# A change to a kernel

A Trainium2 kernel in raw Bass. Each change is traced through the code before it is run; then its result is given, and at the end why.

## The inputs

From the reference program:

~~~python
D_MODEL = 1024
BATCH = 1
SEQ = 512
DEPTH = 2
MLA_HEADS = 6
MLA_Q_RANK = 384
MLA_KV_RANK = 256
MLA_NOPE = 64
MLA_ROPE = 32
MLA_QK = MLA_NOPE + MLA_ROPE
MLA_V = 64
DIFF_HEADS = 4
DIFF_QK = 64
DIFF_V = 2 * DIFF_QK
GQA_HEADS = 6
GQA_KV_HEADS = 2
GQA_GROUP = GQA_HEADS // GQA_KV_HEADS
GQA_DIM = 64
GRID_W = 64
Q_BLOCK = 128
ROPE_THETA = 10000.0
EPS = 1e-6
FFN_HIDDEN = -(-(8 * D_MODEL) // (3 * 256)) * 256
IN_SIZES = [
    MLA_Q_RANK, MLA_KV_RANK, MLA_ROPE,
    DIFF_HEADS * 2 * DIFF_QK, DIFF_HEADS * 2 * DIFF_QK, DIFF_HEADS * DIFF_V,
    GQA_HEADS * GQA_DIM, GQA_KV_HEADS * GQA_DIM, GQA_KV_HEADS * GQA_DIM,
]
IN_WIDTH = sum(IN_SIZES)
IN_OFFSETS = [int(v) for v in np.cumsum(IN_SIZES)[:-1]]
MIX_WIDTH = MLA_HEADS * MLA_V + DIFF_HEADS * DIFF_V + GQA_HEADS * GQA_DIM
DEPTH_2 = 1
CTX_LEN = 256
CHUNK = 64
GLA_HEADS = 4
GLA_DK = D_MODEL // 2
GLA_DV = D_MODEL
GLA_DK_HEAD = GLA_DK // GLA_HEADS
GLA_DV_HEAD = GLA_DV // GLA_HEADS
GLA_RANK = 16
def setup_inputs(seed=0):
    out = dict(first_inputs(seed))
    for name, value in second_inputs(seed + 1).items():
        if name != "x":
            out[name + "_2"] = value
    return out
def setup_inputs(seed=0):
    import zlib
    import numpy as np
    out = dict(_drawn_inputs(seed))
    spreads = {}
    factors = {'mla_q_norm': 8.0,
     'mla_kv_norm': 5.486,
     'mla_q_gain': 8.0,
     'mla_k_gain': 8.0,
     'gqa_q_gain': 8.0,
     'gqa_k_gain': 8.0,
     'mlstm_conv_w_2': 7.554,
     'mlstm_conv_b_2': 8.0,
     'mlstm_norm_g_2': 3.428}
    for name, (base, spread) in spreads.items():
        noise = np.random.default_rng([zlib.crc32(name.encode()), seed]).standard_normal(out[name].shape)
        drawn = base * np.exp(spread * noise) if base else spread * noise
        out[name] = jnp.asarray(drawn.astype(out[name].dtype))
    for name, factor in factors.items():
        out[name] = (out[name] * factor).astype(out[name].dtype)
    return out
~~~

## The kernel

This version passes the check below. Parts that the changes do not touch are left out, as marked.

~~~python
import numpy as np
from contextlib import ExitStack
import concourse.bass as bass
from concourse import mybir
F32 = mybir.dt.float32
ALU = mybir.AluOpType
ACT = mybir.ActivationFunctionType
AX = mybir.AxisListType
D, S, L, P = 1024, 512, 2, 128
KT, TT = D // P, S // P
EPS = 1e-6
AH, AR, AC, AN, AQK, AV = 6, 384, 256, 64, 96, 64
# ... lines 13 to 17 left out
FF = 2816
FT = FF // P
# ... lines 20 to 30 left out
class Program:
    def __init__(self, engine, chain=None):
        self.e, self.chain, self.seen = engine, chain, {}
    def more(self, sem, k=1):
        self.seen[sem] = self.seen.get(sem, 0) + k
        self.e.wait_ge(sem, self.seen[sem])
    def do(self, ins, sem=None):
        sem = sem or self.chain
        ins.then_inc(sem, 1)
        self.more(sem)
    def also(self, sem):
        self.e.sem_inc(sem, 1)
    def release(self, sem):
        self.also(sem)
        self.seen[sem] = self.seen.get(sem, 0) + 1
# ... lines 46 to 57 left out
def build(nc, A, out):
    ctx = ExitStack()
    with ctx:
        def sb(name, shape, dt=F32):
            return ctx.enter_context(nc.sbuf_tensor(name, shape, dt))
        def sem(name):
            return ctx.enter_context(nc.semaphore(name))
# ... lines 65 to 68 left out
        eps = sb("eps", [P, 1])
# ... lines 70 to 74 left out
        gG = C[:, 1920:2176].rearrange("p (a b c) -> p a b c", a=2, b=2)
        gO = C[:, 2176:2432].rearrange("p (a b) -> p a b", a=2)
        fg = sb("fg", [P, L, 2 * KT + 5])
        lq = C[:, 2432:2944].rearrange("p (a b c) -> p a b c", a=2, b=4)
        lams = sb("lams", [P, L, 4])
        linit = sb("linit", [P, L, 2])
        cvec = sb("cvec", [P, KT, 2])
        bada = sb("bada", [P, 48])
        vec2 = sb("vec2", [P, 5, KT])
        convw = sb("convw", [P, 3, KT])
        convb = sb("convb", [P, KT])
        bdec = sb("bdec", [P, 2, NH2])
        bgate = sb("bgate", [NH2, 4])
        mod = sb("mod", [P, 48, 2])
        gm = sb("gm", [P, 3, KT])
        dec = sb("dec", [P, 2, NC2])
        ssg = sb("ssg", [P, TT])
        rsg = sb("rsg", [P, TT])
        den = sb("den", [P, 1])
        emc = sb("emc", [P, 2, TT, NH2])
        mrow = sb("mrow", [NH2, 2, 4, 6])
        U32 = mybir.dt.uint32
        tri = C[:, 2560:2816].bitcast(U32).rearrange("p (a b) -> p a b", a=2)
        tribias = C[:, 0:256].rearrange("p (a b) -> p a b", a=2)
        pick = C[0:NH2, 256:768].rearrange("p (a b) -> p a b", a=NH2)
# ... lines 100 to 105 stand in the diff
        ss = sb("ss", [P, TT, 16])
        rs = sb("rs", [P, TT, 16])
        rsA = sb("rsA", [P, TT, 12])
        ssO = sb("ssO", [P, TT, BH])
        krt = sb("krt", [P, TT, RD])
        NSLOT, SLOT = 3, 4096
        with ExitStack() as mixing:
            U = mixing.enter_context(nc.sbuf_tensor("U", [P, KT, 768], F32))
            R = mixing.enter_context(nc.sbuf_tensor("R", [P, 26624], F32))
            ring = mixing.enter_context(nc.sbuf_tensor("ring", [P, NSLOT, SLOT], F32))
        with ExitStack() as parts:
            UP = parts.enter_context(nc.sbuf_tensor("U_parts", [P, KT, 768], mybir.dt.float32r))
            QK_AT = 14208
            parts.enter_context(nc.sbuf_tensor("R_before", [P, QK_AT + 7 * S], F32))
            x_low_last = parts.enter_context(nc.sbuf_tensor("x_low_last", [P, S], mybir.dt.float32r))
            parts.enter_context(nc.sbuf_tensor("R_between", [P, 5 * S], F32))
            x_lows = parts.enter_context(nc.sbuf_tensor("x_lows", [P, KT - 1, S], mybir.dt.float32r))
            parts.enter_context(nc.sbuf_tensor("R_after", [P, 26624 - QK_AT - 20 * S], F32))
            ring_parts = parts.enter_context(nc.sbuf_tensor("ring_parts", [P, NSLOT, SLOT], mybir.dt.float32r))
        xn = U[:, :, 256:768]
        FR = mybir.dt.float32r
        xH = sb("xH", [P, KT, S], FR)
        xL0 = sb("xL0", [P, KT // 2, S], FR)
        hH = sb("hH", [P, FT, S], FR)
        hL = sb("hL", [P, FT, S], FR)
        xL1 = sb("xL1", [P, KT // 2, S], FR)
        kept = sb("kept", [P, 2048])
        FP = 2 * KT * P
        raws = sb("raws", [P, 2, FP])
        wH = sb("wH", [P, 2, FP], FR)
        wL = sb("wL", [P, 2, FP], FR)
# ... lines 137 to 227 left out
        const_in = sem("const_in")
        fg_in = [sem(f"fg_in{l}") for l in range(L)]
        x_in = sem("x_in")
        w_in = [sem(f"w_in{i}") for i in range(NSLOT)]
        read_by = []
        a_full, a_free = sem("a_full"), sem("a_free")
        d_full, d_free = sem("d_full"), sem("d_free")
        s_full, s_max, s_exp = sem("s_full"), sem("s_max"), sem("s_exp")
        act_step, dve_step, pool_step = sem("act_step"), sem("dve_step"), sem("pool_step")
        setup = sem("setup")
        sq_ready, folded = sem("sq_ready"), sem("folded")
        root_ready = sem("root_ready")
        xn_ready = sem("xn_ready")
        x_ready = sem("x_ready")
        c_ready = sem("c_ready")
        csq_ready = sem("csq_ready")
        hsq_ready, hsq_used = sem("hsq_ready"), sem("hsq_used")
        ss_ready, rt_ready = sem("ss_ready"), sem("rt_ready")
        inv_ready = sem("inv_ready")
        piece_high, piece_low = sem("piece_high"), sem("piece_low")
        c_in = sem("c_in")
        gqa_inv_ready = sem("gqa_inv_ready")
        bT_ready, gT_ready, aT_ready = sem("bT_ready"), sem("gT_ready"), sem("aT_ready")
        o_ready = sem("o_ready")
# ... lines 252 to 257 stand in the diff
        out_done = sem("out_done")
        vec_in, tab_in, ctx_in = sem("vec_in"), sem("tab_in"), sem("ctx_in")
        cs_ready, mod_ready = sem("cs_ready"), sem("mod_ready")
        ctx_ready = sem("ctx_ready")
        z_ready, min_ready, ln_ready, b_ready, b2_ready = sem("z_ready"), sem("min_ready"), sem("ln_ready"), sem("b_ready"), sem("b2_ready")
        ekd_ready, eq_ready, ek_ready, dec_ready = sem("ekd_ready"), sem("eq_ready"), sem("ek_ready"), sem("dec_ready")
        qk_decayed = sem("qk_decayed")
        sc_ready, st_ready = sem("sc_ready"), sem("st_ready")
        og_ready, og_root, og_normed, y_ready = sem("og_ready"), sem("og_root"), sem("og_normed"), sem("y_ready")
        head_in = sem("head_in")
        gr_ready, gr_abs, gr_min, gr_ln, rows_ready, rows_exp = [sem(n) for n in ("gr_ready", "gr_abs", "gr_min", "gr_ln", "rows_ready", "rows_exp")]
        emc_ready, u_permuted = sem("emc_ready"), sem("u_permuted")
        raw_ready, conv_ready, mqk_ready = sem("raw_ready"), sem("conv_ready"), sem("mqk_ready")
        kdm_ready, wexp_in, wexp_ready, kq_ready = sem("kdm_ready"), sem("wexp_in"), sem("wexp_ready"), sem("kq_ready")
        gate_ready, gate_used, br_ready = sem("gate_ready"), sem("gate_used"), sem("br_ready")
        def slot(i, k, c, off=0):
            return ring[:, i, off:off + k * c].rearrange("p (k c) -> p k c", k=k)
        def cols(w, a, b):
            return w.rearrange("(k p) c -> p k c", p=P)[:, :, a:b]
        c0 = AR + AC
        c1 = c0 + RD
        WO = [[(0, 384), (384, 768), (768, 1024)], [(0, 256), (256, 512), (512, 768), (768, 1024)]]
        HK = FT // 2
        NF = FT + 2 * KT
        FFN_W = [(A["w_gate_up"][0], A["w_down"][0]), (A["w_gate_up"][1], A["w_down"][1]),
                 (A["w_ffn_in_2"][0], A["w_ffn_out_2"][0])]
        f_by = []
        before = []
# ... lines 286 to 292 left out
        L_PIECES = len(W_IN) + 2 + 6 * D // AW // L + len(WO[0])
# ... lines 294 to 296 left out
        def layer_pieces(l):
            w = A["w_in"][l]
            for _, a, n in W_IN:
# ... lines 300 to 308 left out
        NADA = 6 * D // AW // L
# ... lines 310 to 332 left out
        N_CONST = 4 + L * (6 + 1 + 4)
# ... lines 334 to 337 left out
        def norm_rope_A(pg, e, l, t, tmp):
            for j in range(2):
                Tq = T[:, t, j * 576:(j + 1) * 576].rearrange("p (h d) -> p h d", h=AH)
                pg.do(e.tensor_tensor(Tq, Tq, bc(rsA[:, t, j * 6:(j + 1) * 6], AQK, 2), ALU.mult))
                pg.do(e.tensor_tensor(Tq, Tq, bc(gA[:, l, j, :], AH, 1), ALU.mult))
# ... lines 343 to 347 left out
                pg.do(e.tensor_tensor(ta, r, bc(ropeA[:, t, 0, :], AH, 1), ALU.mult))
                pg.do(e.tensor_tensor(tb, sw, sin, ALU.mult))
                pg.do(e.tensor_tensor(r, ta, tb.rearrange("p h s d -> p h (s d)"), ALU.add),
# ... lines 351 to 377 left out
        def permute(pg, e, k, scratch):
            pg.do(e.tensor_copy(scratch.rearrange("p (c r) -> p c r", r=8), xn[:, k, :].rearrange("p (r c) -> p c r", c=64)))
            pg.do(e.tensor_copy(xn[:, k, :], scratch))
# ... lines 381 to 389 left out
        def _(pool):
            pg = Program(pool, pool_step)
# ... lines 392 to 413 left out
                small(gO[:, l, :], rows(A["diff_out_gain"][l]))
                for j, nm in enumerate(["diff_lq1", "diff_lk1", "diff_lq2", "diff_lk2"]):
                    small(lq[:, l, j, :], rows(A[nm][l]))
            n2 = 0
            def vector(dst, src):
                nonlocal n2
                pool.dma_start(dst, src, allow_slow_non_contiguous=True).then_inc(vec_in, 16)
                n2 += 1
            def by_feature(v):
                return v.rearrange("(k p) -> p k", p=P)
            def vectors():
                for j, c in enumerate((A["c_2"][0], A["c_ctx_2"])):
                    pool.dma_start(cvec[:, :, j], by_feature(c), allow_slow_non_contiguous=True).then_inc(c_in, 16)
            def more_vectors():
                vector(bada[:, :], by_feature(A["b_ada_2"][0]))
                for j, nm in enumerate(["norm1_g_2", "norm2_g_2", "final_g_2", "gla_norm_g_2", "mlstm_norm_g_2"]):
                    vector(vec2[:, j, :], by_feature(A[nm] if nm == "final_g_2" else A[nm][0]))
                for j in range(3):
                    vector(convw[:, j, :], by_feature(A["mlstm_conv_w_2"][0, j]))
                vector(convb[:, :], by_feature(A["mlstm_conv_b_2"][0]))
                for d in range(2):
                    vector(bdec[:, d, :], by_feature(A["gla_b_dec_2"][0, d]))
                vector(bgate[:, :], A["mlstm_b_gate_2"][0].rearrange("g h -> h g"))
            def low_part(l, j):
                i, n_ = (l * L_PIECES + j) % NSLOT, W_IN[j][2]
# ... lines 439 to 444 stand in the diff
                    pg.more(sq_ready)
# ... lines 446 to 452 stand in the diff
                    low_part(l, j)
                    if l == 0 and j < len(between):
                        between[j]()
                if l == 0:
                    more_vectors()
                    assert n == N_CONST and n2 == N_VEC, (n, n2)
                pg.more(gqa_inv_ready)
                for t in range(TT):
                    rotate(pg, nc.gpsimd, t, Tg, 8, GD, gG, ropeG, gT_ready, l, 6, True)
                pg.more(inv_ready)
# ... lines 463 to 468 stand in the diff
            pool.dma_start(tribias, A["c_tribias"]).then_inc(tab_in, 16)
            pool.dma_start(tri, A["c_tri"]).then_inc(tab_in, 16)
            pool.dma_start(pick, A["c_pick"]).then_inc(tab_in, 16)
            pg.do(nc.gpsimd.memset(wup, 0.0))
            for d in range(2):
                pool.dma_start(wup[d * RANK:(d + 1) * RANK, d, :], A["gla_w_up_2"][0, d]).then_inc(tab_in, 16)
            fold_squares()
            pg.more(x_ready, KT)
            pool.dma_start(ctxin, A["ctx_2"][0].rearrange("(t p) c -> p t c", p=P)).then_inc(ctx_in, 16)
            pool.wait_ge(head_in, NH2)
            for k in range(POOL_TILES):
# ... lines 480 to 487 stand in the diff
            ab, db = Banks(A_BANKS, a_full, a_free), Banks(D_BANKS, d_full, d_free)
            piece = 0
            got = [0] * NSLOT
            def weights(dmas=1):
                nonlocal piece
                i = piece % NSLOT
                got[i] += 16 * dmas
                pe.wait_ge(w_in[i], got[i])
                piece += 1
                return i
            def mm(o, a, b, first, last):
                return nc.tensor.matmul(o, a, b, start=first, stop=last)
            def group(ring_, o, pairs):
                for k, (a, b) in enumerate(pairs):
                    ins = mm(o, a, b, k == 0, k == len(pairs) - 1)
                return ins
            def transposes(views, rows_):
                bank = ab.fill(pe)
                for t, v in enumerate(views):
                    ins = nc.tensor.transpose(bank[0:rows_, t * P:(t + 1) * P], v, ident[:, :])
                ins.then_inc(a_full, 1)
            pe.wait_ge(x_in, 32)
            for k in range(KT):
                transposes([xin[:, t, k * P:(k + 1) * P] for t in range(TT)], P)
            pe.wait_ge(setup, 2)
            def norm_sums(src, nt, ks, bank=None):
                if bank is None:
                    bank = ab.fill(pe)
                for k in ks:
                    pp.more(sq_ready)
                    for t in range(nt):
                        ins = nc.tensor.matmul(bank[:, t:t + 1], src(k)[:, t * P:(t + 1) * P], ones[:, 0:1],
                                               start=k == 0 and t == 0, stop=k == KT - 1, skip_group_check=True)
                    if k == KT - 1:
                        ins.then_inc(a_full, 1)
                return bank
            def folded_sums():
                bank = ab.fill(pe)
                for n, k in enumerate((0, KT - 1)):
                    if n == 0:
                        pp.more(folded)
                    else:
                        pp.more(sq_ready, KT)
                    for t in range(TT):
                        ins = nc.tensor.matmul(bank[:, t:t + 1], X(k)[:, t * P:(t + 1) * P], ones[:, 0:1],
                                               start=n == 0 and t == 0, stop=n == 1, skip_group_check=True)
                ins.then_inc(a_full, 1)
# ... lines 535 to 562 left out
            def attend(units, l):
# ... lines 564 to 566 left out
                def scores(j):
                    q, k, _ = units[j]
# ... lines 569 to 575 left out
                        .then_inc(d_full, 1)
                evacuated = ab.n
                rows_taken = modulation()
                pe.wait_ge(a_free, evacuated)
                if u0 >= 1:
                    pe.wait_ge(s_exp, u0)
                for j in range(3):
                    scores(j)
                transposed = []
                for j in range(N):
                    u = u0 + j
                    pe.wait_ge(s_exp, u + 1)
                    transposes([P3[u % 3][:, s * P:(s + 1) * P] for s in range(TT)], P)
                    transposed.append(ab.n)
                    if j + 3 < N:
                        scores(j + 3)
                    if j >= 1:
                        values(j - 1)
                    if rows_taken:
                        modulation_columns(rows_taken)
                        rows_taken = None
                    if j in ADA_AT[N, unit % 80]:
                        rows_taken = modulation()
                values(N - 1)
                unit += N
# ... lines 601 to 607 stand in the diff
                    i = weights()
                    pp.more(piece_low)
                    high, low = piece_parts(i, n)
                    def three(o, lhs, rhs):
                        nonlocal unseen
                        for k in range(KT):
                            if unseen:
                                pp.more(xn_ready)
                                unseen -= 1
                            mm(o, lhs(k)[0], rhs(k)[0], k == 0, False)
                            mm(o, lhs(k)[0], rhs(k)[1], False, False)
                            ins = mm(o, lhs(k)[1], rhs(k)[0], False, k == KT - 1)
                        ins.then_inc(a_full, 1)
                    def by_token(c, width):
                        for t in range(TT):
                            three(ab.fill(pe)[:, 0:width],
                                  lambda k: [x(k)[:, t * P:(t + 1) * P] for x in (x_high, x_low)],
                                  lambda k: [p_[:, k, c:c + width] for p_ in (high, low)])
                    if what == "latent":
                        for m in range(n // P):
                            three(ab.fill(pe)[:, :], lambda k: [p_[:, k, m * P:(m + 1) * P] for p_ in (high, low)],
                                  lambda k: [x_high(k), x_low(k)])
                        if n % P:
                            m = n // P * P
                            three(ab.fill(pe)[0:RD, :], lambda k: [p_[:, k, m:m + RD] for p_ in (high, low)],
# ... lines 633 to 686 left out
                        for n, k in enumerate(MIX_ORDER):
                            if a + m == 0:
                                if 0 < n < 8:
                                    output_tile(n + 2)
                                pe.wait_ge(a_free, first + n + 1)
                            if bank is None:
                                bank = db.fill(pe)
                            ins = mm(bank[:, :], w[:, k, m * P:(m + 1) * P], mixT[:, k, :], n == 0, n == 9)
                        ins.then_inc(d_full, 1)
                    read_by.append((d_full, db.n))
                ffn(l)
            def ffn(l):
                before.append(len(read_by))
                folded_sums()
                spread_roots(S)
                def products(o, w, act_h, act_l, ks, first, last, on_tile=None):
                    for k in ks:
                        if on_tile:
                            on_tile(k)
                        wh, wl = w
                        mm(o, wh(k), act_h(k), first and k == ks[0], False)
                        mm(o, wh(k), act_l(k), False, False)
                        ins = mm(o, wl(k), act_h(k), False, last and k == ks[-1])
                    return ins
# ... lines 711 to 717 stand in the diff
                            bank = b_.fill(pe)
                            products(bank[:, :], w, lambda k: xH[:, k, :], xl, list(range(KT)), True, True,
                                     (lambda k: pp.more(xn_ready)) if q == 0 and n == 0 else None).then_inc(b_.filled, 1)
                        f_by.append((d_full, db.n))
                    else:
                        a = (q - FT) % 2
                        w = [(lambda k, t=t: t[:, g % 2, (k - a * HK) * P:(k - a * HK + 1) * P]) for t in (wH, wL)]
                        if a == 0:
                            bank = db.fill(pe)
                        ins = products(bank[:, :], w, lambda k: hH[:, k, :], lambda k: hL[:, k, :],
                                       list(range(a * HK, (a + 1) * HK)), a == 0, a == 1,
                                       (lambda k: pp.more(h_ready)) if q < FT + 2 else None)
                        if a == 0:
                            ins.then_inc(half_read, 1)
                            f_by.append((half_read, l * KT + (q - FT) // 2 + 1))
                        else:
                            ins.then_inc(d_full, 1)
                            f_by.append((d_full, db.n))
                folded_sums()
            for l in range(L):
                layer(l)
            Xc = lambda k: U0[:, k, :]
            def job(ring_, o, pairs):
                bank = ring_.fill(pe)
# ... lines 742 to 751 left out
            norm_sums(Xc, CT, range(KT))
# ... lines 753 to 756 left out
            job(ab, lambda b: b[0:32, :], [(w[:, k, :], X(k)) for k in range(KT)])
# ... lines 758 to 761 left out
            def projections(gates_first=False):
# ... lines 763 to 767 left out
                def steps(name, m=0):
# ... lines 769 to 774 left out
                    if name == "q":
                        o, pairs = bank[:, :], [(slot(i, KT, DK)[:, k, :], X(k)) for k in range(KT)]
                    elif name == "k":
                        w = slot(i, KT, DK, KT * DK)
                        o = bank[:, 0:256] if m == 0 else bank[:, :]
                        pairs = [(w[:, k, :], (Xc, X)[m](k)) for k in range(KT)]
                    elif name == "v":
                        w = slot(i, KT, DV, 2 * KT * DK)
                        f_, t = (Xc, m) if m < CT else (X, m - CT)
                        o, pairs = bank[:, 0:DV], [(f_(k)[:, t * P:(t + 1) * P], w[:, k, :]) for k in range(KT)]
                    else:
                        o, pairs = bank[:, :], [(slot(i, KT, DV)[:, k, m * P:(m + 1) * P], X(k)) for k in range(KT)]
# ... lines 787 to 793 left out
            def run(steps):
                for _ in steps:
                    pass
            def some(steps, n):
                for _ in range(n):
# ... lines 799 to 810 left out
            def gla_scan(h, d, nxt):
                _, _, v_, _ = head(h)
# ... lines 813 to 871 left out
            job(ab, lambda b: b[0:16, :], [(w[:, k, :], X(k)) for k in range(KT)])
# ... lines 873 to 892 left out
            def mlstm_scan(h, d, nxt):
                q_, k_, v_, _ = head(h)
# ... lines 895 to 931 left out
            def branch_gates(i, n):
                w = branch_weights(i)[2 * n]
                job(ab, lambda b: b[:, :], [(w[:, k, :], X(k)) for k in range(KT)])
# ... lines 935 to 966 left out
                read_by.append((d_full, db.n))
            ffn(L)
            spread_roots(S)
            pp.more(xn_ready, KT)
            for t in range(TT):
                for half in range(2):
                    bank = ab.fill(pe)
                    for f in range(4):
                        ins = nc.tensor.transpose(bank[:, f * P:(f + 1) * P], xn[:, half * 4 + f, t * P:(t + 1) * P], ident[:, :])
                    ins.then_inc(a_full, 1)
        @block.sync
        def _(sp):
            sp.dma_start(xin, A["x"][0].rearrange("(t p) c -> p t c", p=P)).then_inc(x_in, 16)
            sp.dma_start(ident[:, :], A["c_ident"][:, :]).then_inc(x_in, 16)
            n = 0
            def load(piece):
                nonlocal n
                i = n % NSLOT
                if n >= NSLOT:
                    sp.wait_ge(*read_by[n - NSLOT])
                for dst, src in piece(i):
                    sp.dma_start(dst, src).then_inc(w_in[i], 16)
                n += 1
            def load_ffn(l):
                up_down = FFN_W[l]
# ... lines 992 to 999 stand in the diff
                            sp.dma_start(r[:, a * KT * P:(a + 1) * KT * P].rearrange("p (k c) -> p k c", k=KT),
                                         cols(up_down[0], a * FF + q * P, a * FF + (q + 1) * P)).then_inc(raw_in[g % 2], 16)
                    else:
                        m, a = (q - FT) // 2, (q - FT) % 2
                        sp.dma_start(r[:, 0:HK * P].rearrange("p (k c) -> p k c", k=HK),
                                     cols(up_down[1], m * P, (m + 1) * P)[:, a * HK:(a + 1) * HK, :]).then_inc(raw_in[g % 2], 16)
                sp.wait_ge(*f_by[(l + 1) * NF - 1])
            for l in range(L):
                for piece in layer_pieces(l):
                    load(piece)
                load_ffn(l)
            for piece in second_pieces():
                load(piece)
            load_ffn(L)
            sp.wait_ge(out_done, 16)
        @block.scalar
        def _(act):
            ap = Program(act, act_step)
            ab = Banks(A_BANKS, a_full, a_free)
            f = nc.scalar.activation
            for k in range(KT):
                bank = ab.take(act)
                ap.do(f(xT[:, k, :], bank[:, :], ACT.Copy), a_free)
                ap.also(x_ready)
            act.wait_ge(setup, 2)
            unit = 0
            sqn = 0
            raw_count = [0, 0]
            ada = 0
# ... lines 1029 to 1034 stand in the diff
                ap.also(root_ready)
            def head_squares(src, n):
                nonlocal sqn
                if sqn >= 2:
                    act.wait_ge(hsq_used, sqn - 1)
                ap.do(f(SQ[:, sqn % 2, 0:n], src, ACT.Square), hsq_ready)
                sqn += 1
            def copy_out(dst, src, sem=None):
                ap.do(f(dst, src, ACT.Copy), sem)
            def softmaxes(N):
                nonlocal unit, ada
                u0 = unit
                def expo(u):
                    act.wait_ge(s_max, u + 1)
                    ap.do(f(P3[u % 3], S_BANKS[u % 3][:, :], ACT.Exp, bias=nmax[:, u % 4:u % 4 + 1],
                            accum_out=rsum[:, u % 4:u % 4 + 1]), s_exp)
                def take_rows():
                    bank = ab.take(act)
                    copy_out(mod_row, bank[0:2, 0:AW], a_free)
                take_rows()
                columns_due = True
                expo(u0)
                expo(u0 + 1)
                for j in range(N):
                    if j + 2 < N:
                        expo(u0 + j + 2)
                    bank = ab.take(act)
                    copy_out(PTb[:, (u0 + j) % 2, :], bank[:, :], a_free)
                    if columns_due:
                        bank = ab.take(act)
                        copy_out(mod[:, 2 * ada:2 * ada + 2, :], bank[:, 0:4].rearrange("p (a b) -> p a b", b=2), a_free)
                        ada += 1
                        columns_due = False
                    if j in ADA_AT[N, unit % 80]:
                        take_rows()
                        columns_due = True
# ... lines 1071 to 1076 stand in the diff
                pieces = iter(range(len(W_IN)))
                def split_next():
                    j = next(pieces, None)
                    if j is not None:
                        p_ = l * L_PIECES + j
                        i, n = p_ % NSLOT, W_IN[j][2]
                        act.wait_ge(w_in[i], 16 * (p_ // NSLOT + 1))
                        ap.do(f(piece_parts(i, n)[0], slot(i, KT, n), ACT.Copy), piece_high)
                split_next()
                for k in range(KT):
                    ap.more(scaled)
                    ap.do(f(x_high(k), Pb[:, k % 2, :], ACT.Copy), high_ready)
                split_next()
                for j in range(4):
                    for t in range(TT):
                        bank = ab.take(act)
                        copy_out(T[:, t, j * 256:(j + 1) * 256], bank[:, 0:256], a_free)
                        head_squares(T[:, t, j * 256:(j + 1) * 256], 256)
                        if t == 1:
                            split_next()
                ap.more(ss_ready)
                ap.do(f(rs[:, :, :], ss[:, :, :], ACT.Sqrt, bias=eps[:, :], scale=1.0 / BD), rt_ready)
                for j in range(5):
                    bank = ab.take(act)
                    copy_out(cT[:, j, :], bank[:, :], a_free)
# ... lines 1102 to 1106 left out
                for j, n in ((0, AR), (1, AC)):
                    bank = ab.take(act)
                    ap.do(f(PTb[:, j, :], bank[:, :], ACT.Sqrt, bias=eps[:, :], scale=1.0 / n), a_free)
# ... lines 1110 to 1131 left out
                ap.do(f(rs[:, :, 0:8], ss[:, :, 0:8], ACT.Sqrt, bias=eps[:, :], scale=1.0 / GD), rt_ready)
# ... lines 1133 to 1145 left out
                        bank = ab.take(act)
                        b = bank[:, 0:384].rearrange("p (h c) -> p h c", h=3)
                        tk = T[:, t, 576 + half * 288:576 + (half + 1) * 288].rearrange("p (h c) -> p h c", h=3)
                        copy_out(tk[:, :, 0:AN], b[:, :, 0:AN])
                        copy_out(V[:, t, half * 192:(half + 1) * 192].rearrange("p (h c) -> p h c", h=3), b[:, :, AN:], a_free)
                        copy_out(tk[:, :, AN:], bc(krt[:, t, :], 3, 1))
                        head_squares(T[:, t, 576 + half * 288:576 + (half + 1) * 288], 288)
                ap.more(ss_ready)
                ap.do(f(rsA[:, :, :], ss[:, :, 0:12], ACT.Sqrt, bias=eps[:, :], scale=1.0 / AQK), rt_ready)
                if l == 0:
                    act.wait_ge(lam_dot, L)
                    ap.do(f(lams[:, :, 2:4], lams[:, :, 0:2], ACT.Exp), lam_exp)
                softmaxes(32)
                for h in range(8):
                    bank = ab.take(act)
                    copy_out(QK[0:64, 8 + h, :], bank[0:64, :], a_free)
                ap.more(ss_ready)
                ap.do(f(ssO[:, :, :], ssO[:, :, :], ACT.Sqrt, bias=eps[:, :], scale=1.0 / BV), rt_ready)
                softmaxes(24)
                for h in range(12):
                    bank = ab.take(act)
                    copy_out(QK[0:96, A_SLOTS[h], :], bank[0:96, :], a_free)
                softmaxes(24)
                for h in MIX_ORDER:
                    bank = ab.take(act)
# ... lines 1171 to 1176 stand in the diff
                def split_high(q):
                    g = l * NF + q
                    act.wait_ge(*(f_by[g - 2] if q >= 2 else read_by[before[l] - 1]))
                    raw_count[g % 2] += 32 if q < FT else 16
                    act.wait_ge(raw_in[g % 2], raw_count[g % 2])
                    n = FP if q < FT else HK * P
                    ap.do(f(wH[:, g % 2, 0:n], raws[:, g % 2, 0:n], ACT.Copy), wh_ready)
                split_high(0)
                for k in range(KT):
                    ap.more(scaled)
                    ap.do(f(xH[:, k, :], Pb[:, k % 2, :], ACT.Copy), high_ready)
                split_high(1)
                for q in range(NF):
                    if q < FT:
                        bank = ab.take(act)
                        if l * FT + q >= 2:
                            act.wait_ge(silu_used, l * FT + q - 1)
                        ap.do(f(Pb[:, q % 2, :], bank[:, :], ACT.Silu), a_free)
# ... lines 1195 to 1200 stand in the diff
                layer(l)
            act.wait_ge(vec_in, 16 * N_VEC)
            root()
            for kp in range(4):
                bank = ab.take(act)
                ap.do(f(ctxT[:, 2 * kp:2 * kp + 2, :], bank[:, :].rearrange("p (k c) -> p k c", k=2), ACT.Copy), a_free)
            ap.also(ctx_ready)
            for k in range(KT):
                ap.do(f(U0[:, k, :], ctxT[:, k, :], ACT.Square), sq_ready)
            root(CT)
            for a, n in ((256, 512), (0, 256)):
                bank = ab.take(act)
                copy_out(lrT[:, a:a + n], bank[0:32, 0:n], a_free)
            def evacuate(h, *jobs):
                q_, k_, v_, g_ = head(h)
                mlstm = h >= NH2
                for name, m in jobs:
                    if h >= 2:
                        act.wait_ge(y_ready, h - 1)
                    bank = ab.take(act)
                    if name == "v":
                        copy_out(v_[:, m, 0:DV], bank[:, 0:DV], a_free)
                    elif name == "gate":
                        ap.do(f(g_[:, m, :], bank[:, :], ACT.Sigmoid if mlstm else ACT.Silu), a_free)
                        if m == 1 and not mlstm:
                            ap.also(head_in)
                    elif mlstm:
# ... lines 1228 to 1231 left out
                    elif name == "q":
# ... lines 1233 to 1257 left out
            def head_norm(scratch):
# ... lines 1259 to 1261 left out
                ap.do(f(rsg[:, :], ssg[:, :], ACT.Sqrt, bias=eps[:, :], scale=1.0 / DV), og_root)
# ... lines 1263 to 1289 left out
            def activate(h):
                q_, k_, _, _ = head(h)
# ... lines 1292 to 1332 left out
            ffn_silu(L)
# ... lines 1334 to 1336 left out
        def _(dve):
# ... lines 1338 to 1341 left out
            vp.do(v.memset(eps[:, :], EPS), setup)
            vp.do(v.memset(ss[:, :, :], 1.0))
            def set_gains():
                dve.wait_ge(const_in, 16 * N_CONST)
                for l in range(L):
# ... lines 1347 to 1349 left out
                    vp.do(v.tensor_reduce(lams[:, l, 0:2], lq[:, l, 0:4:2, :], AX.X, ALU.add), lam_dot)
                    vp.do(v.tensor_scalar(gO[:, l, :], gO[:, l, :], linit[:, l, 1:2], None, ALU.mult))
            def set_lambda():
                dve.wait_ge(lam_exp, 1)
                for l in range(L):
                    vp.do(v.tensor_tensor(lams[:, l, 0:1], lams[:, l, 3:4], lams[:, l, 2:3], ALU.subtract))
                    vp.do(v.tensor_tensor(lams[:, l, 0:1], lams[:, l, 0:1], linit[:, l, 0:1], ALU.subtract))
# ... lines 1357 to 1374 left out
            def sums(dst, heads):
# ... lines 1376 to 1378 left out
                vp.do(v.tensor_reduce(dst, SQ[:, sqn % 2, 0:heads[0] * d_].rearrange("p (h d) -> p h d", h=heads[0]),
                                      AX.X, ALU.add), hsq_used)
                sqn += 1
            def units(N, post):
                nonlocal unit
                u0 = unit
                def rowmax(u):
                    dve.wait_ge(s_full, u + 1)
                    vp.do(v.tensor_reduce(nmax[:, u % 4:u % 4 + 1], S_BANKS[u % 3][:, :], AX.X, ALU.max, negate=True), s_max)
# ... lines 1388 to 1398 left out
            def layer(l):
# ... lines 1400 to 1450 left out
                for t in range(TT):
                    o = O[:, t, 384:896]
                    vp.do(v.tensor_tensor(vtmp[:, 0, 0:512], o, o, ALU.mult))
                    vp.do(v.tensor_reduce(ssO[:, t, :], vtmp[:, 0, 0:512].rearrange("p (h d) -> p h d", h=BH), AX.X, ALU.add))
# ... lines 1455 to 1462 left out
                units(24, post_at(0))
                for m in range(KT):
                    bank = db.take(dve)
                    vp.do(v.tensor_tensor(xT[:, m, :], xT[:, m, :], bank[:, :], ALU.add), d_free)
                    vp.also(x_ready)
                ffn_norm(l, first_gain(l, KT))
                ffn_products(l)
                ffn_sums(l, lambda m, bank: vp.do(v.tensor_tensor(xT[:, m, :], xT[:, m, :], bank[:, :], ALU.add), d_free))
            def norm_into_parts(gain, shift, x_l, x_h, beside=None):
                inv = spread()
                if beside:
                    beside()
                def low(k):
                    vp.more(high_ready)
                    vp.do(v.tensor_tensor(x_l(k), Pb[:, k % 2, :], x_h(k).bitcast(F32), ALU.subtract), xn_ready)
                for k in range(KT):
                    t = Pb[:, k % 2, :]
                    vp.do(v.scalar_tensor_tensor(t, xT[:, k, :], gain(k), inv, ALU.mult, ALU.mult),
                          scaled if shift is None else None)
                    if shift is not None:
                        vp.do(v.tensor_scalar(t, t, shift(k), None, ALU.add), scaled)
                    if k >= 1:
                        low(k - 1)
                low(KT - 1)
# ... lines 1487 to 1493 stand in the diff
                vp.do(v.tensor_tensor(low, value, high.bitcast(F32), ALU.subtract), sem)
            def split_low(l, q):
                g = l * NF + q
                vp.more(wh_ready)
                n = FP if q < FT else HK * P
                vp.do(v.tensor_tensor(wL[:, g % 2, 0:n], raws[:, g % 2, 0:n], wH[:, g % 2, 0:n].bitcast(F32), ALU.subtract), wl_ready)
            def ffn_products(l):
                for j in range(FT):
                    bank = db.take(dve)
                    vp.more(silu_ready)
                    t = PTb[:, 1, :]
                    vp.do(v.tensor_tensor(t, Pb[:, j % 2, :], bank[:, :], ALU.mult), d_free)
                    vp.also(silu_used)
                    split_low(l, j + 2)
                    split(hH[:, j, :], hL[:, j, :], t, h_ready)
            def ffn_sums(l, add):
                for m in range(KT):
                    if FT + 2 * m + 2 < NF:
                        split_low(l, FT + 2 * m + 2)
                    bank = db.take(dve)
                    add(m, bank)
                    vp.also(x_ready)
                    if FT + 2 * m + 3 < NF:
                        split_low(l, FT + 2 * m + 3)
            for l in range(L):
# ... lines 1519 to 1531 left out
            def decays(h, d):
                q_, k_, _, _ = head(h)
# ... lines 1534 to 1538 left out
                vp.do(v.tensor_tensor(W1, W1, W2, ALU.subtract))
# ... lines 1540 to 1543 left out
                vp.do(v.tensor_tensor(W1.rearrange("p (c l) -> p c l", l=CH), bc(last, CH, 2), b, ALU.subtract), b2_ready)
# ... lines 1545 to 1602 left out
            vp.do(v.tensor_tensor(LF, LF, LT, ALU.subtract))
            def rows(d):
# ... lines 1605 to 1623 left out
                vp.do(v.tensor_tensor(e, bl, ml, ALU.subtract))
                vp.do(v.tensor_tensor(mrow[:, d, 2, :], e, mp, ALU.add))
                vp.do(v.tensor_tensor(rT, gi, b, ALU.subtract))
# ... lines 1627 to 1629 left out
                vp.do(v.tensor_tensor(rE[d], b[:, 256:768], m[:, 256:768], ALU.subtract))
                vp.do(v.tensor_tensor(rWI[d].rearrange("p (c l) -> p c l", l=P), rE[d].rearrange("p (c l) -> p c l", l=P),
                                      bc(mp[:, 2:6], P, 2), ALU.add), rows_ready)
            def convolve(h):
                q_, k_, v_, _ = head(h)
# ... lines 1635 to 1649 left out
            def mlstm_outputs(h, d):
                q_, k_, _, _ = head(h)
# ... lines 1652 to 1698 left out
            ffn_norm(L, lambda k: gm[:, 2, k:k + 1], lambda k: mod[:, sh2 + k, 0:1])
            ffn_products(L)
            ffn_sums(L, lambda m, bank: vp.do(v.scalar_tensor_tensor(
                xT[:, m, :], bank[:, :], mod[:, g2 + m, 0:1], xT[:, m, :], ALU.mult, ALU.add), d_free))
            norm_apply(lambda k: vec2[:, 2, k:k + 1])
def constants():
# ... lines 1705 to 1716 left out
    li = [0.8 - 0.6 * np.exp(-0.3 * l) for l in range(L)]
# ... lines 1718 to 1748 left out
~~~

## The check

Each version is built for the chip and then run in the instruction-level simulator with its race detector on. The run must end, and the outputs must be finite and agree with the reference within bounds. A version can fail by a data race, a semaphore race, a deadlock, NaN or inf, wrong values, a read of memory that it has not written, or a refusal by the build. The simulator fills memory that was never written with NaN and refuses most reads of bytes that still belong to an earlier tile.

## Change 1, to the kernel above

~~~diff
--- before.py
+++ after.py
@@ -100,6 +100,7 @@
         seg = C[:, 768:1536]
         wup = C[0:2 * RANK, 1536:2560].rearrange("p (a b) -> p a b", a=2)
         rt = sb("rt", [P, TT])
+        unused = sb("unused", [P, 1])
         nmax = sb("nmax", [P, 4])
         rsum = sb("rsum", [P, 4])
         rinv = sb("rinv", [P, 4])
@@ -252,6 +253,7 @@
         diag_ready, scaled, high_ready = sem("diag_ready"), sem("scaled"), sem("high_ready")
         raw_in = [sem("raw_in0"), sem("raw_in1")]
         wh_ready, wl_ready, half_read = sem("wh_ready"), sem("wl_ready"), sem("half_read")
+        first_wl_ready = sem("first_wl_ready")
         silu_ready, silu_used = sem("silu_ready"), sem("silu_used")
         h_ready = sem("h_ready")
         lam_dot, lam_exp = sem("lam_dot"), sem("lam_exp")
@@ -439,6 +441,11 @@
                 high, low = piece_parts(i, n_)
                 pg.more(piece_high)
                 pg.do(nc.gpsimd.tensor_tensor(low, slot(i, KT, n_), high.bitcast(F32), ALU.subtract), piece_low)
+            def first_low(l):
+                g = l * NF
+                pool.wait_ge(wh_ready, g + 1)
+                pg.do(nc.gpsimd.tensor_tensor(wL[:, g % 2, :], raws[:, g % 2, :], wH[:, g % 2, :].bitcast(F32), ALU.subtract),
+                      first_wl_ready)
             def fold_squares():
                 pg.more(sq_ready)
                 for k in range(1, KT - 1):
@@ -446,7 +453,7 @@
                     pg.do(nc.gpsimd.tensor_tensor(xn[:, 0, :], xn[:, 0, :], xn[:, k, :], ALU.add), folded if k == KT - 2 else None)
                 pg.seen[sq_ready] += 1
             feature_gains(0)
-            fold_squares()
+            pg.seen[sq_ready] = KT
             between = [tables, lambda: head_gains(0), lambda: head_gains(1), vectors, lambda: feature_gains(1)]
             for l in range(L):
                 for j in range(len(W_IN)):
@@ -463,6 +470,7 @@
                 for t in range(TT):
                     norm_rope_A(pg, nc.gpsimd, l, t, ptmp)
                 fold_squares()
+                first_low(l)
                 if l + 1 < L:
                     fold_squares()
             pg.more(x_ready, KT * 2 * L)
@@ -480,8 +488,9 @@
                 permute(pg, nc.gpsimd, k, ptile)
             pg.also(u_permuted)
             pg.seen[sq_ready] += KT
-            for _ in range(2):
-                fold_squares()
+            fold_squares()
+            first_low(L)
+            fold_squares()
         @block.tensor
         def _(pe):
             pp = Program(pe)
@@ -601,7 +610,7 @@
             X = lambda k: xn[:, k, :]
             def layer(l):
                 if l == 0:
-                    folded_sums()
+                    norm_sums(X, TT, range(KT))
                 spread_roots(S)
                 unseen = KT
                 for what, a, n in W_IN:
@@ -711,7 +720,10 @@
                 xl = lambda k: (xL0 if k < KT // 2 else xL1)[:, k % (KT // 2), :]
                 for q in range(NF):
                     g = l * NF + q
-                    pe.wait_ge(wl_ready, g + 1)
+                    if q == 0:
+                        pe.wait_ge(first_wl_ready, l + 1)
+                    else:
+                        pe.wait_ge(wl_ready, g - l)
                     if q < FT:
                         for n, b_ in ((0, ab), (1, db)):
                             w = [(lambda k, t=t: t[:, g % 2, (n * KT + k) * P:(n * KT + k + 1) * P]) for t in (wH, wL)]
@@ -992,8 +1004,10 @@
                 sp.wait_ge(*read_by[(n - 1) // NSLOT * NSLOT])
                 for q in range(NF):
                     g = l * NF + q
-                    if q >= 2:
-                        sp.wait_ge(wl_ready, g - 1)
+                    if q == 2:
+                        sp.wait_ge(first_wl_ready, l + 1)
+                    elif q > 2:
+                        sp.wait_ge(wl_ready, g - 2 - l)
                     r = raws[:, g % 2, :]
                     if q < FT:
                         for a in range(2):
@@ -1029,6 +1043,8 @@
             def square(k):
                 ap.more(x_ready)
                 ap.do(f(xn[:, k, :], xT[:, k, :], ACT.Square), sq_ready)
+            def root_table():
+                ap.do(f(unused[:, :], eps[:, :], ACT.Sqrt))
             def root(nt=TT):
                 bank = ab.take(act)
                 ap.do(f(rt[:, 0:nt], bank[:, 0:nt], ACT.Sqrt, bias=eps[:, :], scale=1.0 / D), a_free)
@@ -1071,6 +1087,7 @@
                 unit += N
             def layer(l):
                 if l == 0:
+                    root_table()
                     for k in range(KT):
                         square(k)
                 root()
@@ -1171,6 +1188,7 @@
                     copy_out(mixT[:, h, :], bank[:, :], a_free)
                 ffn_silu(l)
             def ffn_silu(l):
+                root_table()
                 for k in range(KT):
                     square(k)
                 root()
@@ -1195,6 +1213,8 @@
                         ap.also(silu_ready)
                     if q + 2 < NF:
                         split_high(q + 2)
+                    if q == FT:
+                        root_table()
                     if q >= FT and (q - FT) % 2:
                         square((q - FT) // 2)
             for l in range(L):
@@ -1487,7 +1507,8 @@
                 vp.release(d_free)
             def ffn_norm(l, gain, shift=None):
                 norm_into_parts(gain, shift, lambda k: (xL0 if k < KT // 2 else xL1)[:, k % (KT // 2), :],
-                                lambda k: xH[:, k, :], lambda: split_low(l, 0))
+                                lambda k: xH[:, k, :])
+                vp.seen[wh_ready] = l * NF + 1
                 split_low(l, 1)
             def split(high, low, value, sem):
                 vp.do(v.tensor_copy(high, value))
~~~

### Trace

1. Hunks in order:
 - SBUF tensor `unused` [P,1], 4 bytes per partition.
 - Semaphore `first_wl_ready`.
 - Pool helper `first_low(l)`: reads `raws` and `wH`, writes `wL`, all in half g % 2.
 - Pool's first `fold_squares()` becomes `pg.seen[sq_ready] = KT`.
 - `first_low(l)` follows the FFN fold in each layer, and `first_low(L)` stands between the last two folds.
 - PE layer 0: `norm_sums` in place of `folded_sums`.
 - PE and SP: new wait values on `wl_ready`, plus waits on `first_wl_ready`.
 - Act: `root_table()`, a dummy Sqrt, in three places.
 - Vector: `split_low(l, 0)` is gone and `vp.seen[wh_ready]` is set by hand.

2. Squares count on Pool. `fold_squares` waits once, then loops k = 1..6, then does `pg.seen[sq_ready] += 1`. One line of the loop is outside the diff's hunks. With one wait per tile it gives 1+6+1 = 8 = KT, and the new assignment is also 8. The second fold thus waits from 9 in both versions.

3. `folded` count. Pool gives one increment per fold, at k == KT - 2, and PE does one `pp.more(folded)` per `folded_sums`. One of each is removed, both the first. The first remaining pair is FFN 0's, value 1 on both sides. On PE, `norm_sums` takes `pp.more(sq_ready)` eight times and `folded_sums` took `pp.more(sq_ready, KT)`, so PE also leaves with 8.

4. PSUM in `norm_sums`. One `ab.fill(pe)` and one `a_full` increment, as before. `start` is true only at k=0, t=0, clearing the bits of the bank. The t=1..3 matmuls find clear bits and overwrite, and k=1..7 add. This matches the Trainium skill's PSUM page: the start flag clears the whole bank's bits, and a matmul without it overwrites where a bit is clear and accumulates where set. All eight tiles are raw squares now, since nothing folds into tile 0; the sum is the same.

5. Could removing the first fold expose `xn` or `C` to an early writer? Pool's next action is `low_part(0, 0)`, which waits `piece_high`. Act issues that in `split_next()` after `root()`, whose `ab.take(act)` waits for the `a_full` posted after the last norm matmul. The table DMAs of `between[0]` come after `low_part`. Act's own writes of high parts stand after `root()` too. Nothing printed overwrites squares before PE has read them.

6. `first_low` input side. NF = 22+16 = 38, so g = 0, 38, 76: always half 0. `pool.wait_ge(wh_ready, g + 1)`: Act gives 38 increments per FFN, so g+1 is exactly `split_high(0)`. Act had waited on `raw_in[0]` first, so `raws` is landed. Only Act increments `wh_ready`, in its own order, so no other increment can meet the wait. The operands are SBUF, the full FP = 2048 columns, with the same subtract and float32r output that `low_part` already uses on Pool.

7. Who still uses the bytes of `wL[:, 0, :]`? U, R and `ring` take 24576+106496+49152 bytes; xH+xL0 match U, hH+hL+xL1+kept match R (45056+45056+8192+8192), and raws/wH/wL are ring slots 0/1/2. So Pool writes into old ring slot 2. PE's reads of that slot precede `read_by[before[l] - 1]`, on which Act waits before `split_high(0)`. The PE page says matmuls complete in program order. Vector's earlier work is covered too: `square` waits each `x_ready` before `root()`. Those waits reach Pool through `wh_ready`.

8. Does a later writer overtake Pool's access?
 - `raws` half 0: SP at q == 2 waits `first_wl_ready >= l+1`, posted on Pool's completion.
 - `wH` half 0: Act's `split_high(2)` waits `f_by[g - 2]`, PE's q=0 product, which followed `first_wl_ready`.
 - `wL` half 0: Vector's `split_low(l, 2)` waits `wh_ready >= l*38+3`, behind that same Act wait.

 Each is ordered.

9. `wl_ready` values. Vector now increments 37 times per FFN.
 - After part q of FFN l the value is 37l+q = g-l, which is PE's wait. l=0, q=1: 1. l=1, q=1: g=39, wait 38 = 37+1. l=2, q=37: g=113, wait 111 = 3*37.
 - SP at q=3 needs part 1: g-2-l = 1 for l=0 and 38 for l=1. At q=37, l=2 it waits 109 = 74+35.

 No wait is off by one. Reloading at q=0,1 of a later FFN remains behind `f_by[(l + 1) * NF - 1]`.

10. Vector's `wh_ready`. `seen` is set to 38l+1, then `split_low(l, 1)` waits 38l+2. Parts 1..37 end at 38l+38, and the next assignment is 38(l+1)+1. Parts 2..23 come in `ffn_products`; `ffn_sums` takes 24..37. None is missed or doubled. `beside` then defaults to None and is tested.

11. Can the new waits form a cycle? Pool waits for Act's `split_high(0)`; Act there needs `root()`, hence PE's `folded_sums`, hence Pool's preceding fold, already issued and finished. SP's q=0 load waits for neither Pool nor `first_wl_ready`. PE q=0 waits for Pool, which waits for neither PE's product nor Vector's norm. Pool's next fold needs squares from the FFN's end, after `first_low`. In FFN L the order is fold, `first_low(L)`, fold. No cycle appears.

12. `root_table`. It reads `eps`, written by the memset that increments `setup`; Act passed `act.wait_ge(setup, 2)`. Other increments of `setup` are unprinted, but Act's `root()` rests on the same wait. `unused` is written only by Act, each `do` waiting on `act_step`, and is never read. sqrt(1e-6) is finite. At q == FT it takes no bank.

13. Space. The large overlay is 180224 bytes; against about 208 KiB that leaves about 32,600 for `C`, `xT` and small tensors. `C` reaches at least column 2944 (11776 bytes), and several allocations are unprinted, so the total cannot be formed. The growth is one 4-byte column plus any padding, ahead of both overlays alike, so their alignment is kept.

14. Weighing. No fault was found. The riskiest access is Pool's write of `wL[:, 0, :]` over old ring bytes, closed by Act's `read_by[before[l] - 1]` wait carried through `wh_ready`. The remainder is the tight space and unprinted lines. The forecast is that the version passes.

Verdict before the run: it passes the check (chance of passing: 90 in 100).

### Result

The version passed the check. It also gave the right result on a Trainium2 chip.

## Why change 1 passed

A near version failed with a data race:

~~~text
RaceCondition: Single-core race (core 0)
WRITE(raws) without proper synchronization with prior op READ(raws) which is Pool instruction #161, but this WRITE is only synchronized with Pool instructions through #160. The current op is SDMA packets on HWDGE queue of SP (qSPDynamicHW) engines 0,1,2,3,4,5,6,7,8,9,10,11,12,13,14,15 (#35 on engine 0).
Prior Instruction I-335 :  PL TensorTensor wait:S[wh_ready]>=1 out=[dt.float32r@wL_set:[[4096, 128], [1, 2048]]] in=[dt.float32@raws_set:[[4096, 128], [1, 2048]], dt.float32@wH_set:[[4096, 128], [1, 2048]]] op=AluOpType.subtract  update:S[first_wl_ready]++1
[cut]
~~~

From that version to this one:

~~~diff
--- before.py
+++ after.py
@@ -1005,6 +1005,8 @@
                 for q in range(NF):
                     g = l * NF + q
-                    if q >= 2:
-                        sp.wait_ge(wl_ready, g - 1)
+                    if q == 2:
+                        sp.wait_ge(first_wl_ready, l + 1)
+                    elif q > 2:
+                        sp.wait_ge(wl_ready, g - 2 - l)
                     r = raws[:, g % 2, :]
                     if q < FT:
~~~

The easiest break is the reload of `raws` half 0. Pool's `first_low` now reads it for part 0, and SP refills it at q = 2. Two lines keep this right: `if q == 2:` followed by `sp.wait_ge(first_wl_ready, l + 1)`, a semaphore that only Pool's subtract increments.

The near version kept `sp.wait_ge(wl_ready, g - 1)`. In layer 0 at q = 2 that asks for 1. Since Vector now begins with part 1, the value 1 means that Vector has read half 1 and says nothing of Pool's subtract. The message names that pair: the SP DMA's WRITE(raws) against I-335, Pool's TensorTensor that waits `wh_ready`>=1 and updates `first_wl_ready`. Before the change, Vector's `split_low(l, 0)` made the first increment, so 1 covered part 0.

The old value would also fail later (not run). With l = 1, q = 2 it asks for 39, which is 37+2: Vector's part 2, whose data that very load brings. The new `g - 2 - l` asks for part q-2: 1 at l=0, q=3 and 38 at l=1, q=3.

The deciding rule comes from code and message: a wait on one engine's increments does not cover another engine's instruction, unless the first engine had waited for it before the counted increment.

The trace in hindsight. The forecast was right. Step 8 decided it: SP at q == 2 waits for Pool's own completion. Step 9 recounts correctly: 37 increments per FFN, PE's last wait 111, SP's last wait 109 = 74+35. Step 12 rested on unprinted increments of `setup`, and step 13 on an allocation total that could not be formed. The pass settles those two for the checker: the build accepts the added column, and no race or deadlock is reported. The separate chip run gave the right result.

To carry over. When one part of a double-buffered stream moves to another engine with its own semaphore, recount every wait on the old semaphore, above all the loader's before it refills the buffer: the same number may now stand for a different half.
